# A change to a kernel

A Trainium2 kernel in raw Bass. Each change is traced through the code before it is run; then its result is given, and at the end why.

## The inputs

From the reference program:

~~~python
D_MODEL = 1024
BATCH = 1
SEQ = 256
DEPTH = 1
CONV_WIDTH = 512
CONV_K = 31
HGRN_HEADS = 4
HGRN_DK = 128
HGRN_DV = 128
HGRN_KW = HGRN_HEADS * HGRN_DK
HGRN_VW = HGRN_HEADS * HGRN_DV
CHUNK = 64
MEM_LEN = 256
XA_HEADS = 4
XA_HEAD_DIM = D_MODEL // XA_HEADS
N_GROUPS = 4
EXPERTS_PER_GROUP = 8
N_EXPERTS = N_GROUPS * EXPERTS_PER_GROUP
TOP_K = 2
D_FF = 512
EPS = 1e-6
ROUTER_BIAS_SCALE = 0.01
_COLS = (CONV_WIDTH, CONV_WIDTH, HGRN_KW, HGRN_KW, HGRN_VW, HGRN_VW, D_MODEL, D_MODEL)
IN_COLS = sum(_COLS)
SPLITS = [sum(_COLS[:i]) for i in range(1, len(_COLS))]
DEPTH_2 = 2
GRID_W = 64
CTX_LEN = 256
HEAD_DIM = 64
NA_HEADS = D_MODEL // 2 // HEAD_DIM
NA_WIN_ROWS = 8
NA_WIN_COLS = 16
DIFF_HEAD_DIM = 64
DIFF_V_DIM = 2 * DIFF_HEAD_DIM
DIFF_HEADS = D_MODEL // 2 // DIFF_V_DIM
NA_WIDTH = NA_HEADS * HEAD_DIM
DIFF_QK_WIDTH = DIFF_HEADS * 2 * DIFF_HEAD_DIM
DIFF_V_WIDTH = DIFF_HEADS * DIFF_V_DIM
ATTN_OUT_WIDTH = NA_WIDTH + DIFF_V_WIDTH
CONV_WIDTH_2 = 3
def setup_inputs(seed=0):
    out = dict(first_inputs(seed))
    for name, value in second_inputs(seed + 1).items():
        if name != "x":
            out[name + "_2"] = value
    return out
def setup_inputs(seed=0):
    import zlib
    import numpy as np
    out = dict(_drawn_inputs(seed))
    spreads = {}
    factors = {'norm_mix_g': 2.85,
     'conv_ln_b': 13.709,
     'hgrn_onorm_g': 5.743,
     'norm_xa_g': 8.0,
     'norm_mem_g': 3.864,
     'router_group_b': 64.0,
     'router_expert_b': 21.376,
     'na_rpb_2': 4.899,
     'conv_b': 8.0,
     'conv_ln_g': 8.0,
     'norm_ffn_g': 8.0}
    for name, (base, spread) in spreads.items():
        noise = np.random.default_rng([zlib.crc32(name.encode()), seed]).standard_normal(out[name].shape)
        drawn = base * np.exp(spread * noise) if base else spread * noise
        out[name] = jnp.asarray(drawn.astype(out[name].dtype))
    for name, factor in factors.items():
        out[name] = (out[name] * factor).astype(out[name].dtype)
    return out
~~~

## The kernel

This version passes the check below. Parts that the changes do not touch are left out, as marked.

~~~python
from contextlib import ExitStack
import concourse.bass as bass
from concourse import mybir
F32 = mybir.dt.float32
U32 = mybir.dt.uint32
I32 = mybir.dt.int32
F32R = mybir.dt.float32r
ALU = mybir.AluOpType
ACT = mybir.ActivationFunctionType
AX = mybir.AxisListType
P = 128
T = 256
TT = T // P
D = 1024
KC = D // P
CW = 512
CC = CW // P
TAPS = 31
CHUNK = 64
XH = 4
XD = D // XH
GROUPS, PER_GROUP = 4, 8
EXPERTS = GROUPS * PER_GROUP
FF = 512
PLACES = 64
# ... lines 26 to 32 left out
NAH, HD = 8, 64
DH = 4
GRID = 64
KEYS = 2 * T
EPS = 1e-6
LAM_INIT = 0.2
RING = 6
# ... lines 40 to 42 left out
BATCH = 4
TURNS = MOD_LEVELS // BATCH + VECTORS - MOD_LEVELS
def u_in(j):
    return 3 * min(j, MOD_IN) + max(j - MOD_IN, 0)
# ... lines 47 to 80 left out
R_MIX, R_XA, R_MEM, R_FFN = 0, 8, 16, 24
R_CONVB, R_LNG, R_LNB, R_LB, R_ONORM, R_SUBLN, R_NG2, R_C, R_CCTX, R_END = 32, 36, 40, 44, 52, 53, 54, 102, 110, 118
R2_TAPS, R2_END = 0, TAPS * CC
R3_MODB, R3_CONV2, R3_END = 0, 72, 96
R4_END = 72
SCRATCH = 14336
def program(nc, x_in, mem, norm_mix_g, w_in, conv_w, conv_b, conv_ln_g, conv_ln_b, conv_w_out, hgrn_lb_logits,
# ... lines 88 to 93 left out
    with ctx:
        def sb(name, shape, dt=F32):
            return ctx.enter_context(nc.sbuf_tensor(name, shape, dt))
        def sem(name):
            return ctx.enter_context(nc.semaphore(name))
        with ExitStack() as between:
            x_split, w_split, d_split, h_split = (
# ... lines 101 to 107 left out
        with ExitStack() as between:
            _, _, home_0, _, back_r, home_1, y_split = (
# ... lines 110 to 112 left out
        with ExitStack() as between:
            _, hi_r, _, ring_r, _, side_r, gate_r = (
# ... lines 115 to 117 left out
        ht = sb("ht", [P, KC, KEYS])
        scratch = sb("scratch", [P, SCRATCH])
        ring = sb("ring", [P, RING, UNIT])
        x = sb("x", [P, TT, D])
        side = sb("side", [P, 2, TT * D])
        cx = side[:, 0, :].rearrange("p (t d) -> p t d", t=TT)
        xn = side[:, 1, :].rearrange("p (t d) -> p t d", t=TT)
        gate_b = sb("gate_b", [P, D])
        mats = sb("mats", [P, 3, P])
        desc = sb("desc", [P, PER_GROUP + 4 * BATCH + KC])
        cols = sb("cols", [P, 4, P])
        means = sb("means", [P, 2, P])
# ... lines 130 to 140 left out
        mod_scale = sb("mod_scale", [P, 8, KC])
        silu_c = sb("silu_c", [P, KC, 32 + 2 * BATCH - 2])
        small = sb("small", [P, 96])
# ... lines 144 to 150 stand in the diff
        lo = ctx.enter_context(nc.psum_tensor("lo", [P, 4, 512], F32))
        hi = ctx.enter_context(nc.psum_tensor("hi", [P, 4, 512], F32))
        ident, flip8, rot = mats[:, 0, :], mats[:, 1, :], mats[:, 2, :]
        def part(at, *shape):
            n = 1
            for s in shape:
                n *= s
            v = scratch[:, at:at + n]
            if len(shape) == 1:
                return v
            if len(shape) == 2:
                return v.rearrange("p (a b) -> p a b", a=shape[0])
            return v.rearrange("p (a b c) -> p a b c", a=shape[0], b=shape[1])
# ... lines 164 to 170 left out
        unit_loaded = [sem(f"unit_loaded{s}") for s in range(RING)]
        unit_used = [sem(f"unit_used{s}") for s in range(RING)]
        x_loaded, mem_loaded, ctx_loaded = sem("x_loaded"), sem("mem_loaded"), sem("ctx_loaded")
        mats_loaded, rows_loaded, consts_loaded, bias_loaded = (sem(n + "_loaded") for n in ("mats", "rows", "consts", "bias"))
        gain_loaded, out_stored = sem("gain_loaded"), sem("out_stored")
        dve_chain, act_chain = sem("dve_chain"), sem("act_chain")
        set_up = sem("set_up")
        cols_turned, cols_ready = sem("cols_turned"), sem("cols_ready")
        col_math = sem("col_math")
        norm_sq, norm_std, norm_xn = sem("norm_sq"), sem("norm_std"), sem("norm_xn")
        norm_turned, norm_ready = sem("norm_turned"), sem("norm_ready")
        x_ready = sem("x_ready")
        def unit_of(n):
            return ring[:, n % RING, :]
        def as_cols(n):
            return unit_of(n).rearrange("p (k n) -> p k n", k=KC)
        def as_rows(n):
            return unit_of(n).rearrange("p (k n) -> p k n", k=4)
        def wait_unit(pe, n):
            pe.wait_ge(unit_loaded[n % RING], 32 * (n // RING + 1))
        def wait_used(eng, n):
            eng.wait_ge(unit_used[n % RING], n // RING + 1)
# ... lines 193 to 259 left out
        def early_weights(q):
            u, tile, a, d = early(q)
            home = (home_0, home_1)[q % 2][:].rearrange("p (k n) -> p k n", k=KC)
            if d is None and u < QUADS:
                n, h = U_QUADS + 15 * u + 5 * a, tile % 4
                w, rest = (v.rearrange("p (k n) -> p k n", k=KC)[:, :, h * P:h * P + P] for v in (unit_of(n), ring_r[:, n % RING, :]))
                return n, w, home, rest
            if d is None:
                n, h = up_unit(0, tile), tile % 2
                w, rest = (v.rearrange("p (a k n) -> p a k n", a=2, k=KC)[:, a, :, h * P:h * P + P] for v in (unit_of(n), ring_r[:, n % RING, :]))
                return n, w, home, rest
            n = down_units(0, u // 2)[u % 2]
            w, rest = (v.rearrange("p (k n) -> p k n", k=4)[:, :, 2 * d * P:2 * d * P + 2 * P] for v in (unit_of(n), ring_r[:, n % RING, :]))
            return n, w, home.rearrange("p k n -> p (k n)").rearrange("p (k n) -> p k n", k=4), rest
        def sg_of(tile):
            return (sg[:, 0], sg[:, 1], rstd_x, rstd_c)[tile % 4]
        def early_bank(q):
            _, tile, a, d = early(q)
            return hi[:, 2 + (q % 2 if d is None else d % 2), :].rearrange("p (e t) -> p e t", e=2)
        def x_sums(i, t):
            return 2 * TT + 1 + TT * (i - PAIRS) + t + 1
        def follows(q):
# ... lines 282 to 287 stand in the diff
            return n, as_cols(n)[:, :, (p % 4) * P:(p % 4 + 1) * P]
        def xa_rows(k):
            n = U_XV + k // 4
# ... lines 291 to 299 left out
        cg_sig, upad, acc = part(0, CC, T), part(1024, CC, 286), part(2168, CC, T)
        qT, kT, cum = part(3192, CC, T), part(4216, CC, T), part(5240, CC, T)
        eb = [part(6264, CC, T), part(0, CC, T)]
        qk = [part(7288, CC, T), part(1024, CC, T)]
        grT = part(8312, CC, T)
        vtok = side[:, 1, 0:TT * CW].rearrange("p (t n) -> p t n", t=TT)
        gcT, grT2 = part(9336, KC, T), part(11384, KC, T)
# ... lines 307 to 319 stand in the diff
        place, chosen, count = part(4608, TT, EXPERTS + 2), part(4736, TT, EXPERTS), part(4800, TT, EXPERTS)
        before_me, numbers = part(13440, P), part(13440 + P, PLACES)
        key, rank, spill, in_order = (part(4352 + EXPERTS * k, EXPERTS) for k in range(4))
        place_by, comb_by, tallied = part(4480, TT, EXPERTS), part(4544, TT, EXPERTS), part(3840, EXPERTS)
        above, taken, masked = part(8192, EXPERTS, EXPERTS), part(9216, EXPERTS, EXPERTS), part(10240, EXPERTS, EXPERTS)
        dn_w, dn_x = part(5120, UNIT), part(9216, KC, T)
        dn_sg, dn_h = part(11264, 4, T), part(12288, 4, T)
        def turn_of(m):
            return m // BATCH if m < MOD_LEVELS else MOD_LEVELS // BATCH + m - MOD_LEVELS
        def first_of(m):
            return m // BATCH * BATCH if m < MOD_LEVELS else m
        mrow = [(part(13440 + P + PLACES, 2 * T), tmp[:])[turn_of(m) % 2 if m < MOD_LEVELS else m % 2] for m in range(VECTORS)]
# ... lines 332 to 335 left out
        moe_gain = desc[:, PER_GROUP + 4 * BATCH:PER_GROUP + 4 * BATCH + KC]
# ... lines 337 to 345 left out
        UNITS = (("n", 0, 0), ("n", 0, 1), ("d", 0, 0), ("n", 1, 0), ("d", 0, 1), ("n", 1, 1), ("d", 1, 0), ("n", 2, 0),
                 ("d", 1, 1), ("n", 2, 1), ("d", 2, 0), ("d", 2, 1), ("d", 3, 0), ("d", 3, 1), ("n", 3, 0), ("n", 3, 1))
        APIECES = 24
        xw = part(8192, KC, 2 * T)
        def att_weights(q):
            n, i = U_ATT + q // 4, q % 4
            by_rows = q // 4 in (2, 5)
            w, rest = (v.rearrange("p (k n) -> p k n", k=KC) for v in (unit_of(n), ring_r[:, n % RING, :]))
            w, rest = (v[:, 2 * i:2 * i + 2, :] if by_rows else v[:, :, i * P:i * P + P] for v in (w, rest))
            home = gate_r[:] if q % 3 == 0 else side_r[:, 0, (q - 1) * D:q * D] if q < 3 else hi_r[:, (q % 3 - 1) * D:q % 3 * D]
            return w, home.rearrange("p (k n) -> p k n", k=2 if by_rows else KC), rest
        xT = x[:, :, :].rearrange("p t d -> p (t d)").rearrange("p (c t) -> p c t", c=KC)
# ... lines 358 to 363 stand in the diff
        rope_loaded = sem("rope_loaded")
        lev_diff, lev_exp, lev_qk, lev_s, lev_kept = (sem("lev_" + n) for n in ("diff", "exp", "qk", "s", "kept"))
        rms_sq, rms_ms, rms_std = (sem("rms_" + n) for n in ("sq", "ms", "std"))
        fm_turned, fm_copied, mix_mm, mix_math, cn_act = (sem(n) for n in ("fm_turned", "fm_copied", "mix_mm", "mix_math", "cn_act"))
        xa_q, xa_k, xa_v, xa_v1 = (sem("xa_" + n) for n in ("q", "k", "v", "v1"))
        sc_s, sc_nm, sc_e, sc_p, sc_t, sc_pt, sc_pv, sc_o = (sem("sc_" + n) for n in ("s", "nm", "e", "p", "t", "pt", "pv", "o"))
        rt_mm, rt_comb, rt_flag, act_in, act_out = (sem(n) for n in ("rt_mm", "rt_comb", "rt_flag", "act_in", "act_out"))
        ex_onehot, ex_weighted, ex_gathered, ex_hg, ex_sgd, ex_hd, ex_turned, ex_hTd, ex_back_turned, ex_back, ex_yd, ex_done = (
            sem("ex_" + n) for n in ("onehot", "weighted", "gathered", "hg", "sg", "h", "turned", "hT", "back_turned", "back", "y", "done"))
        dn_loaded, dn_gu, dn_sgd, dn_hd, dn_down, dn_added = (sem("dn_" + n) for n in ("loaded", "gu", "sg", "h", "down", "added"))
        moe_done, ex_wcol, ex_ylo = sem("moe_done"), sem("ex_wcol"), sem("ex_ylo")
        ex_order = sem("ex_order")
        wcol = small[:, 84:85]
        md_copied, md_turned, md_cols, md_scales = (sem("md_" + n) for n in ("copied", "turned", "cols", "scales"))
# ... lines 378 to 384 stand in the diff
        at_copied, at_rot, at_math = (sem("at_" + n) for n in ("copied", "rot", "math"))
        at_whi, at_wlo, at_wdone, at_xlo, at_half, at_rope, at_mhi, at_mlo = (
            sem("at_" + n) for n in ("whi", "wlo", "wdone", "xlo", "half", "rope", "mhi", "mlo"))
        na_bias = sem("na_bias")
        df_o, df_n = sem("df_o"), sem("df_n")
        cm_half, cm_out, cm_u, cm_tap, cm_v = (sem("cm_" + n) for n in ("half", "out", "u", "tap", "v"))
# ... lines 391 to 393 left out
        def _(sp):
            sp.dma_start(x[:], x_in[0].rearrange("(t p) d -> p t d", p=P)).then_inc(x_loaded, 16)
            for at, v in ((R_C, c_2), (R_MIX, norm_mix_g), (R_XA, norm_xa_g), (R_MEM, norm_mem_g), (R_FFN, norm_ffn_g),
# ... lines 397 to 400 left out
            def load(n, halves):
                if n >= RING:
                    sp.wait_ge(unit_used[n % RING], n // RING)
                for dst, src in halves():
                    sp.dma_start(dst, src).then_inc(unit_loaded[n % RING], 16)
# ... lines 406 to 497 left out
                sp.wait_ge(out_ready, 2 * t + 2)
                sp.dma_start(out[0, t * P:t * P + P, :], xn[:, t, :]).then_inc(out_stored, 16)
            sp.wait_ge(out_stored, 16 * TT)
# ... lines 501 to 514 stand in the diff
            pool.wait_ge(md_scales, 1)
            for dst, src in ((cos, k_rope[:, 0, :]), (sin, k_rope[:, 1, :])):
                pool.dma_start(dst, src).then_inc(rope_loaded, 16)
# ... lines 518 to 523 stand in the diff
                for r in range(2):
                    for a in range(T // GRID):
                        src = bass.AP(rpb_pad.tensor, (7 + a - 2 * t - r) * P, [[1, GRID], [15 * P, NAH], [1, GRID]])
# ... lines 527 to 532 stand in the diff
            def col(r, n=1, t=0):
                return cols[:, t, r:r + n]
            def norm_stats(r, src, turned=0, ready=None, squares=xn, halves=range(TT)):
                if 0 in halves:
                    link(act.activation(small[:, 82:83], eps[:], ACT.Sqrt))
                if turned:
                    act.wait_ge(norm_turned, turned)
                for t in halves:
                    if ready:
                        act.wait_ge(ready[0], TT * ready[1] - TT + t + 1)
                    act.activation(squares[:, t, :], src[:, t, :], ACT.Square, accum_out=ss[:, t:t + 1]).then_inc(norm_sq, 1)
                    act.wait_ge(norm_sq, TT * r + t + 1)
                    act.activation(std[:, t:t + 1], ss[:, t:t + 1], ACT.Sqrt, bias=eps[:], scale=1.0 / D).then_inc(norm_std, 1)
            def norm_out(i, off, scale, shift=None):
                for c in range(4, KC):
                    act.wait_ge(norm_turned, 4 * i + c // 2 + 1)
                    act.activation(ht[:, c, off:off + T] if off is not None else merged[:, c, :], hi[:, c // 2, (c % 2) * T:(c % 2 + 1) * T], ACT.Identity,
                                   scale=scale[:, c:c + 1], bias=shift[:, c:c + 1] if shift is not None else 0.0
                                   ).then_inc(norm_ready, 1)
# ... lines 552 to 554 left out
                act.dma_start(rows[at:at + s.shape[0], 0, :], s).then_inc(rows_loaded, 16)
            act.dma_start(rows[R_NG2:R_C, 0, :], norm_g_2.rearrange("l j (c p) -> (l j c) p", p=P)).then_inc(rows_loaded, 16)
            act.dma_start(rows[0:R2_END, 1, :], conv_w[0].rearrange("j (c p) -> (j c) p", p=P)).then_inc(rows_loaded, 16)
# ... lines 558 to 571 stand in the diff
            def mod_cols(m):
                act.wait_ge(md_turned, turn_of(m) + 1)
# ... lines 574 to 591 stand in the diff
                    mod_cols(BATCH - 1)
            for v in range(1, LEVELS + 4):
                if v <= LEVELS + 1:
                    act.wait_ge(lev_diff, v)
                    act.activation(eb[v % 2], eb[v % 2], ACT.Exp).then_inc(lev_exp, 1)
                if v == 1:
                    mod_copied(MOD_IN)
                elif v == 2:
# ... lines 600 to 602 left out
            act.activation(eb[0], acc, ACT.Square).then_inc(rms_sq, 1)
            mod_cols(MOD_LEVELS - 1)
            act.wait_ge(rms_ms, 1)
            act.activation(eb[1][:, 0, :], hi[:, 1, 0:T], ACT.Sqrt, bias=eps[:], scale=1.0).then_inc(rms_std, 1)
            act.wait_ge(mix_math, 2)
            for c in range(CC):
                act.activation(acc[:, c, :], acc[:, c, :], ACT.Silu, scale=col(R_LNG + c), bias=col(R_LNB + c)).then_inc(cn_act, 1)
            act.wait_ge(mix_mm, 2)
            act.activation(eb[0], hi[:, 2:4, :], ACT.Square).then_inc(rms_sq, 1)
            act.wait_ge(rms_ms, 2)
            link(act.activation(eb[0], hi[:, 0:2, :], ACT.Ln, bias=eps[:], scale=1.0))
            act.activation(eb[0], eb[0], ACT.Exp, scale=-0.5).then_inc(rms_std, 1)
# ... lines 615 to 617 left out
            def round_up(n, w, dst, step):
# ... lines 619 to 621 left out
                act.activation(dst, w, ACT.Copy).then_inc(gs_hi, 1)
# ... lines 623 to 717 left out
            def early_round(q):
                if q >= 2:
                    act.wait_ge(piece_done, q - 1)
                n, w, home, _ = early_weights(q)
# ... lines 722 to 726 left out
            def early_piece(q, ahead):
                _, tile, a, d = early(q)
# ... lines 729 to 781 left out
            def norm_hi(use, c, shift, dst, src):
                act.wait_ge(un_done, KC * use + c + 1)
                act.activation(dst, src, ACT.Identity, bias=shift[:, c:c + 1], scale=1.0).then_inc(xn_hi, 1)
            def hidden_hi(f, s):
                act.wait_ge(h_mul, FTILES * f + s + 1)
                act.activation(hs[:, s % 8, 0], ub[:, s % 2], ACT.Copy).then_inc(h_hi, 1)
            def up_tile(f, s):
# ... lines 789 to 791 left out
                act.activation(sg[:, s % 2], lo[:, 2 * (s % 2), T:2 * T], ACT.Copy).then_inc(g_half, 1)
                round_next(up_q(f, s, 0))
                act.wait_ge(g_sum, n + 1 - FTILES)
                act.activation(sg[:, s % 2], sg[:, s % 2], ACT.Silu).then_inc(g_silu, 1)
                round_next(up_q(f, s, 1))
# ... lines 797 to 812 stand in the diff
            def downs(f, p, use=None, meanwhile=None):
                for d in range(KC):
                    round_next(down_q(f, p, d))
# ... lines 816 to 822 left out
                elif use is not None:
# ... lines 824 to 832 left out
            def normed(use, shift):
                for c in range(KC):
                    norm_hi(use, c, shift, xs[:, c, 0], un[:, c])
# ... lines 836 to 839 left out
            for tile in range(EARLY_TILES, FTILES):
                act.wait_ge(piece_done, up_q(0, tile, 0) + 1)
                act.wait_ge(h_mul, tile - 1)
                act.activation(sg[:, tile % 2], lo[:, 2 * (tile % 2), 0:T], ACT.Silu).then_inc(g_silu, 1)
# ... lines 844 to 860 left out
            def att_round(q):
# ... lines 862 to 865 left out
                w, home, _ = att_weights(q)
# ... lines 867 to 906 left out
            def att_copy(i):
                kind, _, _ = UNITS[i]
# ... lines 909 to 953 left out
            for c in range(KC):
# ... lines 955 to 960 left out
                act.activation(vm[:, c], ub[:, c % 2], ACT.Copy, scale=col(R3_CONV2 + KC + c, 1, 2)).then_inc(cm_tap, 1)
# ... lines 962 to 980 left out
            act.activation(std[:], ss[:], ACT.Sqrt, bias=eps[:], scale=1.0 / D).then_inc(rms_std, 1)
        @block.tensor
        def _(pe):
            def mm(dst, lhsT, rhs, start=True, stop=True, **kw):
                return pe.matmul(dst, lhsT, rhs, start=start, stop=stop, **kw)
# ... lines 986 to 996 stand in the diff
                        ins = mm(dst(t), lhsT(k, t), as_cols(n)[:, k, :], k == 0, k == KC - 1)
                ins.then_inc(unit_used[n % RING], 1)
            def pair(ps, b):
                return lambda f: ps[:, b + f // 2, (f % 2) * T:(f % 2 + 1) * T]
            def norm(i):
                for t in range(TT):
                    pe.wait_ge(norm_xn, TT * i + t + 1)
                    for c in range(KC):
                        ins = pe.transpose(hi[:, c // 2, (c % 2) * T + t * P:(c % 2) * T + t * P + P], xn[:, t, c * P:c * P + P], ident)
                        if t == TT - 1 and c % 2:
# ... lines 1007 to 1014 stand in the diff
            pe.wait_ge(rows_loaded, 16 * 17)
            for t, n in enumerate((R_END, R2_END, R3_END, R4_END)):
# ... lines 1017 to 1023 stand in the diff
                q = m - first_of(m)
                if m >= MOD_LEVELS and j == 0:
                    pe.wait_ge(md_cols, turn_of(m - 4))
                n = u_mod(m) + j
                wait_unit(pe, n)
                for k in range(4):
                    for c in range(2):
                        for h in range(2):
                            g = 2 * h + k % 2
                            ins = mm(mbank[m][32 * g:32 * g + 32, c * T:c * T + T], silu_c[:, 4 * j + k, 2 * BATCH - 2 - 2 * q:2 * BATCH + 30 - 2 * q],
                                     as_rows(n)[:, k, c * 512 + h * T:c * 512 + h * T + T], q + j + c == 0 and k < 2, j == 1 and k >= 2,
                                     tile_position=(0, 32 * g), skip_group_check=True)
                ins.then_inc(unit_used[n % RING], 1)
# ... lines 1037 to 1039 left out
            def mod_turn(m):
                pe.wait_ge(md_copied, turn_of(m) + 1)
                n = m + 1 - first_of(m)
                turned = tbank[m][:, 0:2 * KC * n].rearrange("p (q v j h b) -> p j b q h v", q=n, v=2, j=2, h=2)
                for j in range(2):
# ... lines 1045 to 1060 stand in the diff
                    pe.wait_ge(consts_loaded, 16 * 8)
                if j == BATCH:
                    mod_turn(BATCH - 1)
            def blocks(b):
                return lambda h, t: lo[:, b + h // 2, (h % 2) * T + t * P:(h % 2) * T + t * P + P]
            pe.wait_ge(mix_fk, 1)
            pe.wait_ge(mix_gate, 3)
            for h in range(CC):
                for t in range(TT):
                    ins = mm(blocks(0)(h, t), kT[:, h, t * P:t * P + P], qT[:, h, t * P:t * P + P])
# ... lines 1071 to 1251 left out
            def scatter(i):
                for t in range(TT):
                    for h in range(2):
                        for a in range(2):
                            ins = mm(hi[:, 2 * t + h, :], back_r[:, t * P:t * P + P], y_split[:, a, h * 512:h * 512 + 512], i + a == 0, i == EX_TURNS - 1 and a == 1,
                                     skip_group_check=True)
# ... lines 1258 to 1301 left out
            def early_piece(q):
# ... lines 1303 to 1323 left out
                n, _, home, rest = early_weights(q)
                frees = q % 12 in (3, 7, 11)
                many = home.shape[1]
                for e in range(1 if d is None else 2):
                    dst, cut = early_bank(q)[:, e], slice(e * P, e * P + P)
                    for k in range(many):
                        rhs = xs[:, k] if d is None else hs[:, (4 * u + k) % 8]
                        last = k == many - 1
# ... lines 1332 to 1432 left out
            def step(q, dst, k, n, rhs):
                ins = mm(dst, wp[:, q % SLOTS, 0, k, :], rhs[:, k].rearrange("p a t -> p (a t)"), k == 0, False, skip_group_check=True)
                if k < len(freed(q)):
                    ins.then_inc(unit_used[freed(q)[k] % RING], 1)
# ... lines 1437 to 1451 left out
            def up_tile(f, s, use, stats):
# ... lines 1453 to 1459 left out
                else:
                    if s == 1 and stats is not None:
                        pe.wait_ge(sd_done, stats + 1)
                    for a in range(2):
# ... lines 1464 to 1473 stand in the diff
                piece(q + d, hi[:, d % 4, :], n, hs)
                if use is not None and d >= 2:
                    squared(use, d - 2)
            def first_two_downs(f, q, e, n):
                pe.wait_ge(h_lo, FTILES * f + FTILES - 1)
                pe.wait_ge(ev_done, e - 2)
# ... lines 1480 to 1486 left out
            def turn_out(d):
                pe.wait_ge(ev_done, E_FFN[4] + 2 * KC + d + 1)
# ... lines 1489 to 1562 left out
            def att_step(q, dst, k, tokens):
                _, home, rest = att_weights(q)
                xh, xl = (v[:, k].rearrange("p a t -> p (a t)")[:, 0:tokens] for v in (xs, hs))
# ... lines 1566 to 1578 left out
            def att_values(q, ps):
                pe.wait_ge(at_wlo, q + 1)
                _, home, rest = att_weights(q)
                for t in range(4):
                    for k in range(2):
                        c = q % 4 * 2 + k
                        xh, xl = (v[:, c, t // 2, t % 2 * P:t % 2 * P + P] for v in (xs, hs))
# ... lines 1586 to 1642 left out
            def att_turn(i):
                kind, _, _ = UNITS[i]
# ... lines 1645 to 1719 left out
        def _(dve):
            link = Link(dve, dve_chain)
            tt, ts, stt = dve.tensor_tensor, dve.tensor_scalar, dve.scalar_tensor_tensor
            def col(r, n=1, t=0):
                return cols[:, t, r:r + n]
# ... lines 1725 to 1727 left out
            def norm_rows(r, src):
                for t in range(TT):
                    rstd_of(r, t)
                    dst, rows_in = xn[:, t, :], src[:, t, :]
                    if r == 3:
                        dst, rows_in = dst.rearrange("q (c p) -> q p c", c=KC), rows_in.rearrange("q (p c) -> q p c", c=KC)
                    ts(dst, rows_in, rstd[:, t:t + 1], None, ALU.mult).then_inc(norm_xn, 1)
            def norm(i, r, src, off, scale, shift=None, meanwhile=None):
                norm_rows(r, src)
                if meanwhile:
                    meanwhile()
                for c in range(4):
                    dve.wait_ge(norm_turned, 4 * i + c // 2 + 1)
                    ps = hi[:, c // 2, (c % 2) * T:(c % 2 + 1) * T]
                    dst = ht[:, c, off:off + T] if off is not None else merged[:, c, :]
                    if shift is None:
                        ins = ts(dst, ps, scale[:, c:c + 1], None, ALU.mult)
                    else:
                        ins = ts(dst, ps, scale[:, c:c + 1], shift[:, c:c + 1], ALU.mult, ALU.add)
                    ins.then_inc(norm_ready, 1)
            def residual(n, dst, signal):
                for k in n:
                    wait_used(dve, k)
                for t in range(TT):
                    ps = hi[:, 2 * t:2 * t + 2, :].rearrange("p a n -> p (a n)")
                    tt(dst[:, t, :], ps, dst[:, t, :], ALU.add).then_inc(signal, 1)
            dve.memset(eps[:], EPS).then_inc(set_up, 1)
            dve.memset(means[:, 0, :], 1.0 / CW).then_inc(set_up, 1)
# ... lines 1756 to 1763 stand in the diff
                dve.tensor_copy(cols[:, t, 0:n], lo[:, 0, t * P:t * P + n]).then_inc(cols_ready, 1)
# ... lines 1765 to 1796 stand in the diff
            def diff(v):
                e = eb[v % 2]
                if v <= LEVELS:
                    c, o, half = halves(cum, v), halves(e, v), 1 << (v - 1)
                    edge = c[:, :, 0, half - 1:half].broadcast_to([P, CC * T // (2 * half), half])
                    link(tt(o[:, :, 0, :], edge, c[:, :, 0, :], ALU.subtract))
                    if v < LEVELS:
                        ins = tt(o[:, :, 1, :], c[:, :, 1, :], edge, ALU.subtract)
                    else:
                        ins = dve.tensor_copy(o[:, :, 1, :], c[:, :, 1, :])
                else:
                    def chunk(a, k):
                        return a[:, :, CHUNK * k:CHUNK * k + CHUNK]
                    def last(k):
# ... lines 1811 to 1819 left out
            def keep(v):
                dve.wait_ge(lev_s, v + 1)
                ps = lo[:, 2 * (v % 2):2 * (v % 2) + 2, :].rearrange("p a (b t s) -> p (a b) t s", b=2, t=TT)
                dve.copy_predicated(ST, masks[:, v, :].bitcast(U32).unsqueeze(1).unsqueeze(1).broadcast_to([P, CC, TT, P]), ps).then_inc(lev_kept, 1)
# ... lines 1824 to 1937 left out
            inside, hot1, hot2, rest = (part(4208 + 16 * k, TT, PER_GROUP) for k in range(4))
# ... lines 1939 to 2181 left out
            def normed(use, src, scale, shift, rstd_of_all, meanwhile=()):
                for c in range(KC + 1):
                    if c < KC:
                        scaled(un[:, c], src, c, scale, rstd_of_all)
                    if c in meanwhile:
                        rest_piece(meanwhile.index(c))
                    if c:
                        norm_lo(use, c - 1, shift)
# ... lines 2190 to 2432 left out
    masks = np.zeros((P, 8, P), f)
# ... lines 2434 to 2442 left out
    pair = np.arange(P) % HD // 2
# ... lines 2444 to 2448 left out
    desc = np.zeros((P, PER_GROUP + 4 * BATCH), f)
# ... lines 2450 to 2477 left out
~~~

## The check

Each version is built for the chip and then run in the instruction-level simulator with its race detector on. The run must end, and the outputs must be finite and agree with the reference within bounds. A version can fail by a data race, a semaphore race, a deadlock, NaN or inf, wrong values, a read of memory that it has not written, or a refusal by the build. The simulator fills memory that was never written with NaN and refuses most reads of bytes that still belong to an earlier tile. The race detector takes semaphore waits and drains, with what follows from them, as order. Queue order serves between TensorE's matmuls and transposes, except in the row-tile case below; on another engine it does not order a compute instruction's write after an earlier compute instruction's read, whatever the distance. It also counts as data races, when nothing orders them, two engines on one PSUM bank and 32-partition quadrant, reads included; two matmuls from different row tiles of one tiling mode into one bank and quadrant; and two Pool instructions in which different Q7 cores both read or both write the same 16 partitions, the cores being counted from each operand's start partition. A wait on an engine's compute instruction covers its earlier compute instructions. Most reads of SBUF or PSUM bytes last written under another tensor's name are refused, padding included.

## Change 1, to the kernel above

~~~diff
--- before.py
+++ after.py
@@ -144,7 +144,7 @@
         lbc = sb("lbc", [P, 2, CC])
         subln = sb("subln", [P, 1])
         zero = sb("zero", [P, 1])
-        masks = ht[:, :, T:T + P]
+        masks = side[:, 1, TT * CW:TT * D].rearrange("p (k n) -> p k n", k=KC)
         rows = tmp[:].rearrange("p (a b) -> p a b", b=P)
         cos, sin = silu_c[:].rearrange("p a b -> p (a b)")[:, 0:T], router_w[:].rearrange("p a b -> p (a b)")[:, 0:T]
         window, lam_in = tmp[:, 0:T], tmp[:, T:2 * T].rearrange("p (a b) -> p a b", a=4)
@@ -282,6 +282,14 @@
             return q < Q_ATTO or Q_ATTO + 4 <= q < Q_END
         def rows_of(n, i):
             return as_cols(n)[:, 2 * i:2 * i + 2, :].rearrange("p k n -> p (k n)")
+        IN_PIECES = 40
+        def in_weights(q):
+            n, i = u_in(q // 4), q % 4
+            by_rows = q // 4 == 4
+            w, rest = (v.rearrange("p (k n) -> p k n", k=KC) for v in (unit_of(n), ring_r[:, n % RING, :]))
+            w, rest = (v[:, 2 * i:2 * i + 2, :] if by_rows else v[:, :, i * P:i * P + P] for v in (w, rest))
+            home = (gate_r[:], side_r[:, 0, 0:D], side_r[:, 0, D:2 * D])[q % 3]
+            return w, home.rearrange("p (k n) -> p k n", k=2 if by_rows else KC), rest
         XA_COLS, XA_ROWS = 16, 16
         def cols_of(p):
             n = U_XQ + p // 4
@@ -307,13 +315,14 @@
         ST = ht[:, 0:CC, 0:T].rearrange("p h (t s) -> p h t s", t=TT)
         S01 = ht[:, CC:CC + 2, 0:T].rearrange("p a (b s) -> p a b s", b=2)
         oN = part(4216, CC, T)
-        reset = gate_b[:]
+        reset = part(0, CC * T)
         merged = side[:, 1, :].rearrange("p (c t) -> p c t", c=KC)
         LEVELS = 7
         xq, xk, xv = part(4096, KC, T), part(6144, KC, T), part(0, TT, D)
         xp, xpt, xo = part(2048, XH, TT, T), part(12 * D, 2, 2, T), part(4096, KC, T)
         sg, ub, sq = part(12288, 2, T), part(12800, 2, T), part(13312, 2, T)
         rstd_x, rstd_c = part(13824, T), part(14080, T)
+        first_squares, ADDS = sg[:, 0], KC - 2
         lg = part(4096, TT, GROUPS + EXPERTS)
         hg, onehot, weighted = part(0, KC, 2 * PLACES), part(1024, TT, 2, PLACES), part(1280, TT, 2, PLACES)
         ex_sg, ex_h, ex_hT, summed = part(1536, FF), tmp[:], part(2048, 4, 2 * PLACES), part(3584, T)
@@ -358,6 +367,7 @@
         cT = side[:, 0, :].rearrange("p (c t) -> p c t", c=KC)
         un = vm = merged
         u0 = ht[:, :, T:2 * T]
+        in_hi, in_lo, in_done, in_xlo = (sem("in_" + n) for n in ("hi", "lo", "done", "xlo"))
         mix_u = sem("mix_u")
         mix_cg, mix_q, mix_f, mix_v, mix_g, mix_gate = (sem("mix_" + n) for n in ("cg", "q", "f", "v", "g", "gate"))
         mix_fk, mix_ln_f, mix_scan, conv_step = (sem(n) for n in ("mix_fk", "mix_ln_f", "mix_scan", "conv_step"))
@@ -378,7 +388,7 @@
         ffn_gu, ffn_dn = sem("ffn_gu"), sem("ffn_dn")
         piece_hi, piece_lo, piece_done = (sem("piece_" + n) for n in ("hi", "lo", "done"))
         g_half, g_sum, g_silu, u_sum, h_mul, h_hi, h_lo = (sem(n) for n in ("g_half", "g_sum", "g_silu", "u_sum", "h_mul", "h_hi", "h_lo"))
-        ev_half, ev_done, sq_done, st_done, sd_done, rs_done = (sem(n) for n in ("ev_half", "ev_done", "sq_done", "st_done", "sd_done", "rs_done"))
+        ev_half, ev_done, sq_done, st_done, sd_done, rs_done, add_done = (sem(n) for n in ("ev_half", "ev_done", "sq_done", "st_done", "sd_done", "rs_done", "add_done"))
         un_done, xn_hi, xn_lo = sem("un_done"), sem("xn_hi"), sem("xn_lo")
         xg_ready, fin_sq, out_ready = (sem(n) for n in ("xg_ready", "fin_sq", "out_ready"))
         xs_hi, xs_lo, gs_hi, gs_lo, ds_hi, ds_lo = (sem(n) for n in ("xs_hi", "xs_lo", "gs_hi", "gs_lo", "ds_hi", "ds_lo"))
@@ -501,14 +511,16 @@
         @block.gpsimd
         def _(pool):
             pool.wait_ge(rows_loaded, 16 * 17)
-            for dst, src in ((masks, k_masks), (desc[:, 0:PER_GROUP + 4 * BATCH], k_desc), (moe_gain, norm_ffn_g[0].rearrange("(p c) -> p c", p=P)), (scratch[:, 13440:13440 + P + PLACES], k_rank)):
+            for dst, src in ((desc[:, 0:PER_GROUP + 4 * BATCH], k_desc), (moe_gain, norm_ffn_g[0].rearrange("(p c) -> p c", p=P)), (scratch[:, 13440:13440 + P + PLACES], k_rank)):
                 pool.dma_start(dst, src).then_inc(consts_loaded, 16)
-            pool.dma_start(cx, mem[0].rearrange("(t p) d -> p t d", p=P)).then_inc(mem_loaded, 16)
             pool.dma_start(router_w[:, :, 0:GROUPS], router_group_w[0].rearrange("(p k) n -> p k n", p=P)).then_inc(consts_loaded, 16)
             pool.dma_start(router_w[:, :, GROUPS:], router_expert_w[0].rearrange("(p k) n -> p k n", p=P)).then_inc(consts_loaded, 16)
             pool.dma_start(router_b[:, 0:GROUPS], router_group_b[0].partition_broadcast(P)).then_inc(consts_loaded, 16)
             pool.dma_start(router_b[:, GROUPS:], router_expert_b[0].partition_broadcast(P)).then_inc(consts_loaded, 16)
-            pool.wait_ge(mix_scan, 1)
+            pool.wait_ge(norm_turned, 4)
+            pool.dma_start(masks, k_masks).then_inc(consts_loaded, 16)
+            pool.wait_ge(in_done, IN_PIECES)
+            pool.dma_start(cx, mem[0].rearrange("(t p) d -> p t d", p=P)).then_inc(mem_loaded, 16)
             pool.dma_start(gate_b[:], final_norm_g.partition_broadcast(P)).then_inc(gain_loaded, 16)
             pool.wait_ge(norm_xn, 6)
             pool.dma_start(cx, ctx_2[0].rearrange("(t p) d -> p t d", p=P)).then_inc(ctx_loaded, 16)
@@ -518,6 +530,17 @@
             pool.wait_ge(ex_turned, EX_TURNS)
             for dst, src in ((window, k_window), (lam_in, diff_lambda_2[0].partition_broadcast(P))):
                 pool.dma_start(dst, src).then_inc(rope_loaded, 16)
+            def squares_added(use):
+                for d in range(1, KC - 1):
+                    pool.wait_ge(sq_done, KC * use + d + 1)
+                    n = ADDS * use + d - 1
+                    if d > 1:
+                        pool.wait_ge(add_done, n)
+                    elif use:
+                        pool.wait_ge(st_done, 2 * use)
+                    pool.tensor_tensor(first_squares, sq[:, 0] if d == 1 else first_squares, sq[:, d % 2], ALU.add).then_inc(add_done, 1)
+            squares_added(0)
+            squares_added(1)
             pool.wait_ge(at_wdone, 3)
             pool.wait_ge(at_xlo, 2 * KC)
             for t in range(TT):
@@ -527,6 +550,8 @@
                         pool.dma_start(bias[GRID * r:GRID * r + GRID, t::2, GRID * a:GRID * a + GRID], src).then_inc(bias_loaded, 16)
             pool.wait_ge(at_wdone, APIECES)
             pool.dma_start(gate_b[:], final_g_2.partition_broadcast(P)).then_inc(gain_loaded, 16)
+            for use in range(2, 6):
+                squares_added(use)
         @block.scalar
         def _(act):
             link = Link(act, act_chain)
@@ -558,14 +583,26 @@
             act.dma_start(rows[0:R3_CONV2, 2, :], mod_b_2[0].rearrange("(c p) -> c p", p=P)).then_inc(rows_loaded, 16)
             act.dma_start(rows[R3_CONV2:R3_END, 2, :], conv_w_2[0].rearrange("j (c p) -> (j c) p", p=P)).then_inc(rows_loaded, 16)
             act.dma_start(rows[0:R4_END, 3, :], mod_b_2[1].rearrange("(c p) -> c p", p=P)).then_inc(rows_loaded, 16)
+            def in_round(q):
+                if q % 4 == 0:
+                    wait_unit(act, u_in(q // 4))
+                if q >= 3:
+                    act.wait_ge(in_done, q - 2)
+                w, home, _ = in_weights(q)
+                act.activation(home, w, ACT.Copy).then_inc(in_hi, 1)
             act.wait_ge(set_up, 5)
             act.wait_ge(x_loaded, 16)
             norm_stats(0, x, 0)
+            in_round(0)
             act.wait_ge(cols_ready, 5)
+            for c in range(KC):
+                act.wait_ge(norm_turned, c // 2 + 1)
+                act.activation(x_split[:, 0, c], hi[:, c // 2, (c % 2) * T:(c % 2 + 1) * T], ACT.Identity, scale=col(R_MIX + c)).then_inc(norm_ready, 1)
+            in_round(1)
+            in_round(2)
             act.activation(silu_c[:, :, 2 * BATCH - 2], col(R_C, KC), ACT.Silu).then_inc(col_math, 1)
             act.activation(silu_c[:, :, 2 * BATCH - 1], col(R_CCTX, KC), ACT.Silu).then_inc(col_math, 1)
             act.activation(lbc[:, 0, :], small[:, 0:CC], ACT.Sigmoid).then_inc(col_math, 1)
-            norm_out(0, 0, col(R_MIX, KC))
             def mod_copied(m):
                 wait_used(act, u_mod(m) + 1)
                 act.activation(mrow[m], mbank[m], ACT.Copy).then_inc(md_copied, 1)
@@ -574,18 +611,22 @@
                 at = 2 * KC * first_of(m)
                 act.activation(mod[:].rearrange("p l m v c -> p (l m v c)")[:, at:2 * KC * (m + 1)], tbank[m][:, 0:2 * KC * (m + 1) - at], ACT.Copy).then_inc(md_cols, 1)
             for j in range(10):
+                for q in range(4 * j + 3, min(4 * j + 6, IN_PIECES)):
+                    in_round(q)
                 if j in (1, 2, 3, 5):
                     src, dst, fun, done = {1: (lo[:, 2:4, :], cg_sig, ACT.Sigmoid, mix_cg), 2: (lo[:, 0:2, :], qT, ACT.Silu, mix_q),
                                            3: (lo[:, 2:4, :], cum, ACT.Sigmoid, mix_f), 5: (lo[:, 2:4, :], grT, ACT.Silu, mix_g)}[j]
-                    wait_used(act, u_in(j))
+                    act.wait_ge(in_done, 4 * j + 4)
                     act.activation(dst, src, fun).then_inc(done, 1)
                 elif j == 4:
                     act.wait_ge(mix_fk, 1)
                     act.activation(eb[0], qk[0], ACT.Ln).then_inc(mix_ln_f, 1)
                 elif j >= 6:
-                    wait_used(act, u_in(j))
+                    act.wait_ge(in_done, 4 * j + 4)
                     dst = (gcT if j < 8 else grT2)[:, 4 * (j % 2):4 * (j % 2) + 4, :]
                     act.activation(dst, lo[:, 2 * (j % 2):2 * (j % 2) + 2, :], ACT.Sigmoid).then_inc(mix_gate, 1)
+                if 4 * j + 6 < IN_PIECES:
+                    in_round(4 * j + 6)
                 if j == BATCH - 1:
                     mod_copied(j)
                 if j == BATCH + 1:
@@ -797,16 +838,18 @@
                 if s not in EARLY:
                     hidden_hi(f, s)
             def squares(use, d, e):
-                n = KC * use + d
                 act.wait_ge(ev_done, e + d + 1)
-                if n >= 2:
-                    act.wait_ge(st_done, n - 1)
+                if d >= 2:
+                    act.wait_ge(add_done, ADDS * use + max(1, d - 2))
+                elif use:
+                    act.wait_ge(add_done, ADDS * use)
+                    act.wait_ge(st_done, 2 * use)
                 src = cT if use == 0 else xT
                 act.activation(sq[:, d % 2], src[:, d], ACT.Square).then_inc(sq_done, 1)
                 if d == KC - 2:
                     link(act.activation(small[:, 82:83], eps[:], ACT.Sqrt))
             def deviation(use):
-                act.wait_ge(st_done, KC * (use + 1))
+                act.wait_ge(st_done, 2 * (use + 1))
                 if use:
                     act.wait_ge(rs_done, use)
                 act.activation(rstd_x if use else rstd_c, lo[:, 3, 0:T], ACT.Sqrt, bias=eps[:], scale=P / D).then_inc(sd_done, 1)
@@ -986,11 +1029,30 @@
             def keep_busy(bank, n):
                 for _ in range(n):
                     mm(bank[:, 0:3 * P], ident, mats[:].rearrange("p a n -> p (a n)"), skip_group_check=True)
-            def to_features(n, dst, rhs, chunks, last=True):
-                for f in range(4):
-                    for k in range(chunks):
-                        ins = mm(dst(f), as_cols(n)[:, k, f * P:f * P + P], rhs(k), k == 0, k == chunks - 1)
-                ins.then_inc(unit_used[n % RING], 1)
+            def in_features(q, dst):
+                _, home, rest = in_weights(q)
+                for k in range(KC):
+                    if q == 0:
+                        pe.wait_ge(in_xlo, k + 1)
+                    xh, xl = (x_split[:, a, k, :] for a in range(2))
+                    ins = mm(dst, rest[:, k, :], xh, k == 0, False, skip_group_check=True)
+                    if q % 4 == 3 and k == KC - 1:
+                        ins.then_inc(unit_used[u_in(q // 4) % RING], 1)
+                    mm(dst, home[:, k, :], xh, False, False, skip_group_check=True)
+                    ins = mm(dst, home[:, k, :], xl, False, k == KC - 1, skip_group_check=True)
+                ins.then_inc(in_done, 1)
+            def in_rows(q):
+                _, home, rest = in_weights(q)
+                for t in range(TT):
+                    for k in range(2):
+                        c = q % 4 * 2 + k
+                        xh, xl = (x_split[:, a, c, t * P:t * P + P] for a in range(2))
+                        ins = mm(lo[:, t, :], xh, rest[:, k, :], c == 0, False, skip_group_check=True)
+                        if q % 4 == 3 and t + k == TT:
+                            ins.then_inc(unit_used[u_in(q // 4) % RING], 1)
+                        mm(lo[:, t, :], xh, home[:, k, :], False, False, skip_group_check=True)
+                        ins = mm(lo[:, t, :], xl, home[:, k, :], False, c == KC - 1, skip_group_check=True)
+                ins.then_inc(in_done, 1)
             def to_rows(n, dst, lhsT, tiles=TT):
                 for t in range(tiles):
                     for k in range(KC):
@@ -1007,8 +1069,6 @@
                             ins.then_inc(norm_turned, 1)
             def normed(i):
                 pe.wait_ge(norm_ready, KC * (i + 1))
-            def ht_all(k):
-                return ht[:, k, 0:T]
             def ht_tile(k, t):
                 return ht[:, k, t * P:t * P + P]
             pe.wait_ge(mats_loaded, 16)
@@ -1017,7 +1077,6 @@
                 ins = pe.transpose(lo[:, 0, t * P:t * P + n], rows[0:n, t, :], ident[0:n, 0:n])
             ins.then_inc(cols_turned, 1)
             norm(0)
-            normed(0)
             pe.wait_ge(cols_ready, 4)
             before = [None, None, (mix_u, 1), (mix_cg, 1), (mix_q, 1), (mix_f, 1), (mix_v, 1), (mix_g, 1), (mix_gate, 1), (mix_gate, 2)]
             def mod_unit(m, j):
@@ -1045,16 +1104,17 @@
                     for b in range(2):
                         ins = mm(turned[:, j, b], mrow[m][:, j * T + b * P:j * T + b * P + P], fold[:, 0:4 * n])
                 ins.then_inc(md_turned, 1)
-            pe.wait_ge(col_math, 2)
             for j in range(10):
-                n = u_in(j)
-                wait_unit(pe, n)
                 if before[j]:
                     pe.wait_ge(*before[j])
-                if j == 4:
-                    to_rows(n, lambda t: lo[:, t, :], ht_tile)
-                else:
-                    to_features(n, pair(lo, 2 * (j % 2)), ht_all, KC)
+                for q in range(4 * j, 4 * j + 4):
+                    pe.wait_ge(in_lo, q + 1)
+                    if j == 4:
+                        in_rows(q)
+                    else:
+                        in_features(q, pair(lo, 2 * (j % 2))(q % 4))
+                if j == 0:
+                    pe.wait_ge(col_math, 2)
                 if j < MOD_IN:
                     mod_product(j)
                 if j == 1:
@@ -1464,10 +1524,13 @@
                         if s + a > 1:
                             piece(up_q(f, s, a), lo[:, 2 * (s % 2) + a, :], KC, xs)
             def squared(use, d):
+                if d == KC - 2:
+                    pe.wait_ge(add_done, ADDS * (use + 1))
+                    mm(lo[:, 3, 0:T], means[:, 1, :], first_squares, True, False, skip_group_check=True).then_inc(st_done, 1)
                 if d == KC - 1:
                     keep_busy(lo[:, 0], 2)
-                pe.wait_ge(sq_done, KC * use + d + 1)
-                mm(lo[:, 3, 0:T], means[:, 1, :], sq[:, d % 2], d == 0, d == KC - 1, skip_group_check=True).then_inc(st_done, 1)
+                    pe.wait_ge(sq_done, KC * use + d + 1)
+                    mm(lo[:, 3, 0:T], means[:, 1, :], sq[:, d % 2], False, True, skip_group_check=True).then_inc(st_done, 1)
             def down(q, e, d, n, use):
                 if e + d >= 4:
                     pe.wait_ge(ev_done, e + d - 3)
@@ -1756,8 +1819,6 @@
             dve.memset(means[:, 1, :], 1.0 / P).then_inc(set_up, 1)
             dve.memset(silu_c[:], 0.0).then_inc(set_up, 1)
             dve.memset(upad[:, :, 0:TAPS - 1], 0.0).then_inc(set_up, 1)
-            link(dve.memset(reset, 1.0))
-            link(dve.memset(gate_b[:, 0::CHUNK], 0.0))
             link(dve.memset(zero[:], 0.0))
             dve.wait_ge(cols_turned, 1)
             for t, n in enumerate((R_END, R2_END, R3_END, R4_END)):
@@ -1765,32 +1826,67 @@
             dve.wait_ge(cols_ready, 4)
             tt(small[:, 0:CC], col(R_LB, CC), col(R_LB + CC, CC), ALU.subtract).then_inc(cols_ready, 1)
             link(ts(subln[:], col(R_SUBLN), 1.0 - LAM_INIT, None, ALU.mult))
-            norm(0, 0, x, 0, col(R_MIX, KC))
+            def in_rest(q):
+                dve.wait_ge(in_hi, q + 1)
+                w, home, rest = in_weights(q)
+                tt(rest, w, home.bitcast(F32), ALU.subtract).then_inc(in_lo, 1)
+            taps_done = [0]
+            def conv_tap():
+                j = taps_done[0]
+                taps_done[0] += 1
+                for c in range(CC if j < TAPS else 0):
+                    if j == 0:
+                        ins = ts(acc[:, c, :], upad[:, c, 0:T], col(R2_TAPS + c, 1, 1), col(R_CONVB + c), ALU.mult, ALU.add)
+                    else:
+                        dve.wait_ge(conv_step, j * CC + c + 1 - CC)
+                        ins = stt(acc[:, c, :], upad[:, c, j:j + T], col(R2_TAPS + j * CC + c, 1, 1), acc[:, c, :], ALU.mult, ALU.add)
+                    ins.then_inc(conv_step, 1)
+            norm_rows(0, x)
+            in_rest(0)
+            for c in range(KC):
+                dve.wait_ge(norm_ready, c // 2 * 2 + 2)
+                ps = hi[:, c // 2, (c % 2) * T:(c % 2 + 1) * T]
+                stt(x_split[:, 1, c], ps, col(R_MIX + c), x_split[:, 0, c].bitcast(F32), ALU.mult, ALU.subtract).then_inc(in_xlo, 1)
+            in_rest(1)
+            in_rest(2)
             dve.wait_ge(col_math, 3)
             link(ts(lbc[:, 1, :], lbc[:, 0, :], -1.0, 1.0, ALU.mult, ALU.add))
-            dve.wait_ge(mix_cg, 1)
-            wait_used(dve, u_in(0))
-            tt(upad[:, :, TAPS - 1:TAPS - 1 + T], lo[:, 0:2, :].rearrange("p a (b t) -> p (a b) t", b=2), cg_sig, ALU.mult).then_inc(mix_u, 1)
-            dve.wait_ge(mix_f, 1)
-            for c in range(CC):
-                link(ts(qk[0][:, c, :], cum[:, c, :], lbc[:, 1, c:c + 1], lbc[:, 0, c:c + 1], ALU.mult, ALU.add))
-            ts(kT, qk[0], -1.0, 1.0, ALU.mult, ALU.add).then_inc(mix_fk, 1)
-            wait_used(dve, u_in(4))
-            dve.tensor_copy(vtok, lo[:, 0:2, :]).then_inc(mix_v, 1)
-            dve.wait_ge(mix_ln_f, 1)
-            dve.wait_ge(mix_fk, 1)
-            dve.tensor_tensor_scan(cum.rearrange("p a b -> p (a b)"), reset, eb[0].rearrange("p a b -> p (a b)"), 0.0, ALU.mult, ALU.add
-                                   ).then_inc(mix_scan, 1)
-            dve.wait_ge(mix_u, 1)
-            for c in range(CC):
-                ts(acc[:, c, :], upad[:, c, 0:T], col(R2_TAPS + c, 1, 1), col(R_CONVB + c), ALU.mult, ALU.add).then_inc(conv_step, 1)
-            with dve.Fori(1, TAPS) as j:
-                for c in range(CC):
-                    dve.wait_ge(conv_step, j * CC + (c + 1 - CC))
-                    stt(acc[:, c, :], upad[:, c, bass.ds(j, T)], cols[:, 1, bass.ds(j * CC + c, 1)], acc[:, c, :], ALU.mult, ALU.add
-                        ).then_inc(conv_step, 1)
+            for j in range(10):
+                for q in range(4 * j + 3, min(4 * j + 6, IN_PIECES)):
+                    in_rest(q)
+                    if j >= 2:
+                        conv_tap()
+                if j == 1:
+                    dve.wait_ge(mix_cg, 1)
+                    dve.wait_ge(in_done, 4)
+                    tt(upad[:, :, TAPS - 1:TAPS - 1 + T], lo[:, 0:2, :].rearrange("p a (b t) -> p (a b) t", b=2), cg_sig, ALU.mult).then_inc(mix_u, 1)
+                elif j == 3:
+                    dve.wait_ge(mix_f, 1)
+                    for c in range(CC):
+                        link(ts(qk[0][:, c, :], cum[:, c, :], lbc[:, 1, c:c + 1], lbc[:, 0, c:c + 1], ALU.mult, ALU.add))
+                    ts(kT, qk[0], -1.0, 1.0, ALU.mult, ALU.add).then_inc(mix_fk, 1)
+                elif j == 4:
+                    dve.wait_ge(in_done, 20)
+                    dve.tensor_copy(vtok, lo[:, 0:2, :]).then_inc(mix_v, 1)
+                if 4 * j + 6 < IN_PIECES:
+                    in_rest(4 * j + 6)
+                if j == 1:
+                    dve.wait_ge(mix_u, 1)
+                    link(dve.memset(reset, 1.0))
+                    link(dve.memset(reset[:, 0::CHUNK], 0.0))
+                if j == 4:
+                    dve.wait_ge(mix_ln_f, 1)
+                    dve.wait_ge(mix_fk, 1)
+                    dve.tensor_tensor_scan(cum.rearrange("p a b -> p (a b)"), reset, eb[0].rearrange("p a b -> p (a b)"), 0.0, ALU.mult, ALU.add
+                                           ).then_inc(mix_scan, 1)
+                if j:
+                    conv_tap()
+                if j in (2, 5, 6):
+                    conv_tap()
+            while taps_done[0] < TAPS:
+                conv_tap()
             dve.wait_ge(mix_scan, 1)
-            wait_used(dve, u_in(9))
+            dve.wait_ge(in_done, IN_PIECES)
             link(dve.memset(ST, 0.0))
             def halves(a, v):
                 return a.rearrange("p h t -> p (h t)").rearrange("p (n a l) -> p n a l", a=2, l=1 << (v - 1))
~~~

### Trace

1. The hunks, in order.
- `masks` moves from `ht[:, :, T:T + P]` to `side[:, 1, 1024:2048]`.
- `in_weights`: 40 pieces; `home` rotates over `gate_r`, `side_r[:, 0, 0:D]` and `side_r[:, 0, D:2D]`; `rest` is in `ring_r`.
- `reset` moves to `part(0, 1024)`; `first_squares = sg[:, 0]`; `ADDS = 6`.
- New semaphores `in_hi`, `in_lo`, `in_done`, `in_xlo`, `add_done`.
- Pool: the `masks` and `mem` DMAs move later, the `mix_scan` wait goes, `squares_added` is new.
- ACT: `in_round`, writes to `x_split[:, 0, c]`, `in_done` waits; `squares` and `deviation` are recounted.
- PE: `in_features`, `in_rows`, no `normed(0)`, `squared` cut to two matmuls.
- DVE: `in_rest`, `x_split[:, 1, c]`, unrolled `conv_tap`, later `reset` memsets.

2. Piece chain. `in_round(q)` waits `in_done >= q - 2`, so piece q-3, which shares the home, has finished. `in_rest(q)` waits `in_hi >= q + 1` and PE waits `in_lo >= q + 1`. ACT issues rounds 0, 1, 2, then 3, 4, 5, 6 at j=0, then 7 to 10 at j=1. At j=9, `range(39, 40)` gives 39, so there are 40 in all. DVE follows the same list.
Can `before[j]` deadlock? At j=2 PE needs `mix_u`. DVE at j=1 runs rests 7, 8, 9, which need `in_done` 5, 6, 7, all from pieces 4 to 6. It then waits `mix_cg`, which ACT gives at `in_done >= 8` (pieces 4 to 7). Round 10 needs `in_done >= 8` as well. At j=9, `mix_gate >= 2` comes from ACT j=7 at `in_done >= 32`. Every wait points at an earlier piece.

3. First norm. ACT reads `hi[:, c // 2, ...]` for all eight c, giving `norm_ready` 1 to 8, the same total of `KC` as before. DVE waits `c // 2 * 2 + 2`. For c=0 and 1 that is 2, so both ACT reads of bank 0 are complete, while ACT moves on to bank 1. For c=7 it is 8. No bank is shared by two engines. The `stt` has one PSUM tensor input, which is legal. PE waits `in_xlo >= k + 1` at q=0, covering both halves. Where `x_split` lies is left out, and its overlap with `part(...)` tiles cannot be formed.

4. Homes and names. `gate_r` and `side_r[:, 0]` presumably alias `gate_b` and `cx`; the allocation lines are left out. Both DMAs into them now follow `pool.wait_ge(in_done, IN_PIECES)`. The last PE matmul covers all home reads, and DVE's reads precede it through `in_lo`. `masks` overlaps the upper half of `xn`, and its DMA waits `norm_turned >= 4`, the last transpose of norm 0. `vtok` takes `0:1024`, which is disjoint. `consts_loaded` still receives 3 + 4 + 1 = 8 DMAs, matching `16 * 8`.

5. `reset` on `cg_sig`. Both are `part(0, 1024)`. The memset follows `dve.wait_ge(mix_u, 1)`, which orders it after the read of `cg_sig`. The scan at j=4 reads it. `eb[1]`, the same bytes, is written only after `dve.wait_ge(mix_scan, 1)`, and that line closes the reuse.

6. Taps. Calls: j=1 gives 1; j=2 gives 3+2; j=3 and 4 give 4 each; j=5 and 6 give 5 each; j=7 gives 4. That totals 28, and j=8 brings taps 28 to 30. Later calls run `range(0)`. Tap j, column c waits `conv_step >= 4j + c - 3`, the increment of tap j-1 at column c. The read of `upad` follows the `mix_u` wait.

7. The adds, use 0. Pool d=1 waits `sq_done >= 2` and writes `sg0 = sq0 + sq1` (`add_done` 1). Then d=2 waits `sq_done >= 3` and `add_done >= 1`, and so on to d=6 (`add_done` 6). ACT overwriting `sq[:, d % 2]`: d=2 and d=3 wait 1; d=4 waits 2, the add of square 2; d=7 waits 5, the add of square 5. PE sums squares 0 to 6 after `add_done >= 6`, then adds square 7. `st_done` rises by 2 per use, matching `deviation`. For use 1, ACT d=0 waits `add_done >= 6` and `st_done >= 2`. The operands are SBUF starting at partition 0, legal for Pool, and the successive adds are semaphore-chained.

8. Who else uses `sg[:, 0]`? `up_tile` has ACT write `sg[:, s % 2]` by Copy and Silu, and the multiply behind `h_mul` reads it. Within one FFN, are the adds ordered after those accesses? The first add waits `sq_done`, the square waits `ev_done`, and that follows the down matmuls. `first_two_downs` waits `h_lo >= FTILES * f + FTILES - 1`, and the last tile is needed by any complete down sum. So reads of `sg` precede the first add when squares and ups belong to the same stream.

9. Interleaving of two streams. `downs(f, p, use, meanwhile)` exists, and use 0 squares `cT` while use 1 squares `xT`. `up_tile(f, s, use, stats)` waits `sd_done` only at `s == 1`, so an up tile 0 can be issued before the statistics of some use are finished. Does ACT then write `sg[:, 0]` for tile 0 while Pool still accumulates there or PE has not read it? The printed write is `act.activation(sg[:, s % 2], lo[:, 2 * (s % 2), T:2 * T], ACT.Copy)`. The diff adds no `add_done` or `st_done` wait before it, and its existing waits are left out. The wait `if s == 1 and stats is not None: pe.wait_ge(sd_done, stats + 1)` protects `lo[:, 3]`, the bank of tile 1 piece a=1, until `deviation` has read it. It does not show that tile 0 precedes that read or the `squared` matmuls.
In `down`, `squared(use, d - 2)` covers squares 0 to 5, which now issue nothing. Squares 6 and 7 are called from lines left out. `up_tile` takes `use`, and `if s + a > 1` shows that pieces (0,0), (0,1) and (1,0) are issued separately, so those calls may sit among the first up pieces. `keep_busy(lo[:, 0], 2)` at d=7 writes bank 0, the target of piece (0,0). That matmul would destroy a live piece, so square 7 comes before piece (0,0) or after its evacuation. If it comes before, ACT's Copy into `sg[:, 0]` waits on a later matmul, which covers PE's read of `first_squares`. An up tile on the same stream also needs the normalised input, which depends on these statistics. The order is not printed, so the question stays open.

10. Pool placement. `squares_added(0)` and `(1)` stand before `at_wdone >= 3`, and uses 2 to 5 stand after `at_wdone >= APIECES`. The final `gate_b` DMA precedes them. This fits two norms before attention and four after; the call sites are left out. The removed `pool.wait_ge(mix_scan, 1)` guarded only the old `reset`.

11. Weighing. All printed counts agree, and no printed line shows a certain fault. The open points rank as follows. First in time is the unseen position of `x_split` against tiles written during the input loop, where the loop once read `ht`. Second is the reuse of `sg[:, 0]` in step 9, a possible race. The riskiest printed new access is Pool's write to `first_squares`, closed against PE's earlier read by `pool.wait_ge(st_done, 2 * use)` and against earlier adds by `pool.wait_ge(add_done, n)`. The forecast is a pass, with a data race as the main alternative.

Verdict before the run: it passes the check (chance of passing: 57 in 100).

### Result

The version passed the check. It also gave the right result on a Trainium2 chip.

## Why change 1 passed

A near version failed with a data race:

~~~text
PsumBankConflict: PSUM bank conflict (core 0): DVE READ(hi) and the earlier Activation READ(hi) both use PSUM bank 4, partitions 0-31, and nothing orders them: the earlier instruction is Activation instruction #17 and engine DVE is only synchronized with Activation instructions through #16.
Prior Instruction I-1554 : ACT Activation wait:S[norm_turned]>=1 out=[dt.float32r@x_split_set+256:[[4096, 128], [1, 256]]] in=[dt.float32@hi_set+256:[[2048, 128], [1, 256]], 0, dt.float32@cols_set+1:[[512, 128], [1, 1]], 0] func=ActivationFunctionType.Identity  update:S[norm_ready]++1
[cut]
~~~

From that version to this one:

~~~diff
--- before.py
+++ after.py
@@ -1845,5 +1845,5 @@
             in_rest(0)
             for c in range(KC):
-                dve.wait_ge(norm_ready, c + 1)
+                dve.wait_ge(norm_ready, c // 2 * 2 + 2)
                 ps = hi[:, c // 2, (c % 2) * T:(c % 2 + 1) * T]
                 stt(x_split[:, 1, c], ps, col(R_MIX + c), x_split[:, 0, c].bitcast(F32), ALU.mult, ALU.subtract).then_inc(in_xlo, 1)
~~~

The tightest place is the first norm. Before the change, DVE's `norm` read chunks 0 to 3 of `hi` and ACT's `norm_out` chunks 4 to 7, so their banks were disjoint. Now both engines read all eight chunks from `hi[:, c // 2, (c % 2) * T:(c % 2 + 1) * T]`, two chunks to a bank.

The rule is in the check and in the Trainium skill, "PSUM — Partial Sum Buffer": two engines on one bank and quadrant collide, read against read and at disjoint columns included. The message agrees with the page.

`dve.wait_ge(norm_ready, c // 2 * 2 + 2)` waits for 2, 2, 4, 4, 6, 6, 8, 8, so DVE enters a bank only after both ACT reads of it are complete.

The near version waited `c + 1`, which covers the data in `x_split[:, 0, c]` but is one short for even c. I-1554 reads `hi_set+256` with `cols_set+1`, which is ACT's c=1. DVE was synchronized only through #16, so the other reader is likely the `stt` at c=0, on the first half of `hi[:, 0]`, reported as bank 4. No chip run of the near version is shown.

The trace in hindsight. Step 3 decided it: it ran `c // 2 * 2 + 2` for c=0, 1 and 7 and closed the shared-bank read that failed the near version. Step 11 nevertheless named Pool's write to `first_squares` as the riskiest access and omitted that wait.

The counts hold on recount: 40 pieces, 8 `consts_loaded` DMAs, 28 taps through j=7, 6 adds per use.

Steps 3, 4, 9 and 10 rested on left-out lines: the place of `x_split`, the aliasing of `gate_r` and `side_r`, the up-tile waits and the call sites of the uses. The pass settles these for the check: the reuse of `sg[:, 0]` in step 9 raised no race in this version.

To carry over. When a change makes ACT and DVE read the same PSUM tile with several chunks to a bank, check that the second engine's wait covers every read the first engine makes of that bank, not only the chunk whose data it needs.
